# A change to a kernel

A Trainium2 kernel in Tile for eight cores. Each change is traced through the code before it is run; then its result is given, and at the end why.

## The inputs

From the reference program:

~~~python
D_MODEL = 1024
BATCH = 1
SEQ = 1024
DEPTH = 1
RET_HEADS = 4
RET_DK = 128
RET_DV = 256
RET_CHUNK = 128
SWA_HEADS = 8
SWA_KV_HEADS = 2
SWA_DH = 64
WINDOW = 128
D_FF = 4 * D_MODEL
EPS = 1e-6
RET_QK = RET_HEADS * RET_DK
RET_V = RET_HEADS * RET_DV
SWA_Q = SWA_HEADS * SWA_DH
SWA_KV = SWA_KV_HEADS * SWA_DH
IN_SPLITS = (RET_QK, RET_QK, RET_V, RET_V, SWA_Q, SWA_KV, SWA_KV, D_MODEL, D_MODEL)
D_IN = sum(IN_SPLITS)
SPLIT_IDX = tuple(int(i) for i in np.cumsum(IN_SPLITS)[:-1])
MIX_WIDTH = D_MODEL
POOL_WIDTH = MIX_WIDTH // 2
POOL_WINDOWS = (2, 4, 8, 16)
N_POOL_GROUPS = len(POOL_WINDOWS)
POOL_GROUP_WIDTH = POOL_WIDTH // N_POOL_GROUPS
ATTN_WIDTH = MIX_WIDTH - POOL_WIDTH
HEAD_DIM = 64
N_HEADS = ATTN_WIDTH // HEAD_DIM
IN_WIDTH = POOL_WIDTH + 3 * ATTN_WIDTH + N_HEADS
D_FF_2 = 4 * D_MODEL
BLOCK_Q = 128
LN_EPS = 1e-5
NEG_INF = -1e30
ALPHA = float((2.0 * DEPTH) ** 0.25)
BETA = float((8.0 * DEPTH) ** -0.25)
_drawn_inputs = setup_float32
def setup_float32(seed=0):
    out = dict(first_inputs(seed))
    for name, value in second_inputs(seed + 1).items():
        if name != "x":
            out[name + "_2"] = value
    return out
def setup_float32(seed=0):
    import zlib
    import numpy as np
    out = dict(_drawn_inputs(seed))
    spreads = {}
    factors = {'post_mix_norm': 3.557,
     'pre_mlp_norm': 4.133,
     'post_mlp_norm': 4.521,
     'b_f_2': 4.328,
     'pool_scale_2': 3.191,
     'ln2_b_2': 2.667}
    for name, (base, spread) in spreads.items():
        noise = np.random.default_rng([zlib.crc32(name.encode()), seed]).standard_normal(out[name].shape)
        drawn = base * np.exp(spread * noise) if base else spread * noise
        out[name] = __import__('jax').numpy.asarray(drawn.astype(out[name].dtype))
    for name, factor in factors.items():
        out[name] = (out[name] * factor).astype(out[name].dtype)
    return out
def setup_inputs():
    return {k: jnp.asarray(v).astype(jnp.bfloat16) for k, v in setup_float32(0).items()}
~~~

## The kernel

This version passes the check below. Lines that stand in the diff are not repeated here, as marked.

~~~python
import numpy as np
import ml_dtypes
from concourse import mybir
import concourse.bass as bass
BF = mybir.dt.bfloat16
F32 = mybir.dt.float32
AF = mybir.ActivationFunctionType
ALU = mybir.AluOpType
AX = mybir.AxisListType
G8 = [list(range(8))]
EPS = 1e-6
LN_EPS = 1e-5
ALPHA = float(2.0 ** 0.25)
NEG = -1e30
WINS = (2, 4, 8, 16)
def input_shard_spec():
    ax = ("core_a", "core_b", "hbm")
    return {
        "x": (None, ax, None),
        "w_up": (None, None, ax),
        "w_down": (None, ax, None),
        "w_mlp1_2": (None, None, ax),
        "w_mlp2_2": (None, ax, None),
        "sinks": (None, ax),
    }
def _tables():
    bf = ml_dtypes.bfloat16
    i = np.arange(128)
    ident = np.eye(128, dtype=np.float32)
    mqk = np.where(i[None, :] > i[:, None], NEG, 0.0).astype(np.float32)
    mkq = np.ascontiguousarray(mqk.T)
    common = np.concatenate([ident, mqk, mkq], axis=1).astype(bf)
    tri = (i[:, None] <= i[None, :]).astype(np.float32)
    ones = np.ones((128, 128), np.float32)
    fcommon = np.concatenate([tri, ones], axis=1)
    percore_f = np.zeros((8, 128, 131), np.float32)
    percore_b = np.zeros((8, 128, 512 + 1024), np.float32)
    k = np.arange(256)
    dist = i[:, None] + 128 - k[None, :]
    valid = (dist >= 0) & (dist < 128)
    for c in range(8):
        h = c // 2
        lg = np.log(1.0 - 2.0 ** (-5.0 - h))
        dmat = np.where(i[None, :] >= i[:, None], np.exp(-lg * (i[:, None] + 1.0)) * 128 ** -0.5, 0.0)
        percore_f[c, :, :128] = dmat
        percore_f[c, :, 128] = np.exp(lg * (127.0 - i)) * 128 ** -0.5
        percore_f[c, :, 129] = np.exp(lg * (i + 1.0))
        percore_f[c, :, 130] = np.exp(lg * 128.0)
        slope = 2.0 ** (-(c + 1.0))
        tab = np.where(valid, -slope * dist, NEG)
        percore_b[c, :, 0:256] = tab
        tab0 = tab.copy()
        tab0[:, :128] = NEG
        percore_b[c, :, 256:512] = tab0
        for g, w in enumerate(WINS):
            cnt = np.minimum(128.0 * c + i + 1.0, float(w))
            band = ((i[:, None] <= i[None, :]) & (i[:, None] > i[None, :] - w)) / cnt[None, :]
            band = band - ident
            percore_b[c, :, 512 + g * 128:512 + (g + 1) * 128] = band
            if c > 0:
                j = np.arange(16) - 16
                hb = (j[:, None] > i[None, :] - w) / cnt[None, :]
                percore_b[c, (c - 1) * 16:c * 16, 1024 + g * 128:1024 + (g + 1) * 128] = hb
    return common, fcommon, percore_f, percore_b.astype(bf)
def kernel(tc, ins, outs):
    nc = tc.nc
    out = outs[0]
    common, fcommon, percore_f, percore_b = _tables()
    t_common = nc.inline_tensor(common, name="t_common")
    t_fcommon = nc.inline_tensor(fcommon, name="t_fcommon")
    t_pf = nc.inline_tensor(percore_f.reshape(8 * 128, 131), name="t_pf")
    t_pb = nc.inline_tensor(percore_b.reshape(8 * 128, 1536), name="t_pb")
    V, S, P, T = nc.vector, nc.scalar, nc.gpsimd, nc.tensor
    sp = nc.sync
    with tc.sbuf_pool(name="sb", bufs=1) as sb, tc.psum_pool(name="pa", bufs=3) as pa, tc.psum_pool(name="pb", bufs=2) as pb:
        def psA(name, shape=(128, 1024), dt=F32):
            return pa.tile(list(shape), dt, tag="A", name=name)
        def psB(name, shape=(128, 512), dt=F32):
# ... lines 79 to 85 stand in the diff
        V.memset(eps5[:], LN_EPS)
        eps64 = st("eps64", [128, 1], F32)
        V.memset(eps64[:], 4.0 * EPS)
        x0 = st("x0", [128, 1024])
        sp.dma_start(out=x0[:], in_=ins["x"][0])
# ... lines 91 to 151 stand in the diff
        def allgather(name, mine, tag):
            ev = [st(f"{name}{j}", [128, 8] + list(m.shape[1:]), tag=f"{tag}{j}") for j, m in enumerate(mine)]
            with tc.collective(replica_groups=G8, shared_outs=[e[:] for e in ev], sems=len(ev)) as cc:
                for j, (e, m) in enumerate(zip(ev, mine)):
                    n = cc.remote_dma_broadcast_einops(e[:], m[:], remote_sem=cc.sems[j], repeat="R p k t -> S p R k t")
                    cc.wait_inc(cc.sems[j], n, acquire=[e[:]])
            return ev
        def alltoall(name, srcs, dsts):
            with tc.collective(replica_groups=G8, shared_outs=[d[:] for d in dsts], sems=len(dsts)) as cc:
# ... lines 161 to 194 stand in the diff
                for h in range(2):
                    T.matmul(prj[b][:, h * 512:(h + 1) * 512], wq[:, k, b * 128:(b + 1) * 128], xk(k)[:, h * 4:(h + 1) * 4, :], start=(k == 0), stop=(k == 7))
        qT = st("qT", [128, 1024])
        kT = st("kT", [128, 1024])
        qsT = st("qsT", [64, 1024])
        ksT = st("ksT", [64, 1024])
        S.copy(out=qT[:], in_=prj[0][:])
        V.tensor_copy(out=kT[:], in_=prj[1][:])
        S.activation(out=qsT[:], in_=prj[2][0:64, :], func=AF.Copy, scale=0.125)
        V.tensor_copy(out=ksT[:], in_=prj[2][64:128, :])
        vt = st("vt", [128, 8, 128])
        vst = st("vst", [128, 8, 65])
        P.memset(vst[:, :, 64:65], 1.0)
        for r2 in range(4):
            p = psB(f"pv{r2}", (128, 2, 256))
            for rr in range(2):
                for k in range(8):
                    T.matmul(p[:, rr, 0:192], xk(k)[:, 2 * r2 + rr, :], wv[:, k, :], start=(k == 0), stop=(k == 7))
            V.tensor_copy(out=vt[:, 2 * r2:2 * r2 + 2, :], in_=p[:, :, 0:128])
            S.copy(out=vst[:, 2 * r2:2 * r2 + 2, 0:64], in_=p[:, :, 128:192])
        ptile = st("ptile", [128, 8, 128])
        for n4 in range(2):
            p = psB(f"rs{n4}", (128, 4, 128))
            for n in range(4):
                c0 = (n4 * 4 + n) * 128
                T.matmul(p[:, n, :], kT[:, c0:c0 + 128], qT[:, c0:c0 + 128], start=True, stop=True)
            V.tensor_tensor(out=ptile[:, n4 * 4:n4 * 4 + 4, :], in0=p[:], in1=pf[:, 0:128].unsqueeze(1).broadcast_to([128, 4, 128]), op=ALU.mult)
        kdec = st("kdec", [128, 8, 128])
        pk = psB("pk", (128, 8, 128), BF)
        for n in range(8):
            T.transpose(out=pk[:, n, :], in_=kT[:, n * 128:(n + 1) * 128], identity=ident)
        S.activation(out=kdec[:], in_=pk[:], func=AF.Copy, scale=pf[:, 128:129])
        kv = psA("kv", (128, 8, 128))
        for n in range(7):
            T.matmul(kv[:, n, :], kdec[:, n, :], vt[:, n, :], start=True, stop=True)
        stf = st("stf", [128, 7, 128], F32)
        stb = st("stb", [128, 7, 128])
        V.tensor_copy(out=stf[:, 0, :], in_=kv[:, 0, :])
        for n in range(1, 7):
            V.scalar_tensor_tensor(out=stf[:, n, :], in0=stf[:, n - 1, :], scalar=pf[:, 130:131], in1=kv[:, n, :], op0=ALU.mult, op1=ALU.add)
        V.tensor_copy(out=stb[:], in_=stf[:])
        po = psA("po", (128, 8, 128))
        for n in range(8):
            T.matmul(po[:, n, :], ptile[:, n, :], vt[:, n, :], start=True, stop=(n == 0))
            if n:
                T.matmul(po[:, n, :], qT[:, n * 128:(n + 1) * 128], stb[:, n - 1, :], start=False, stop=True)
        o_s = st("o_s", [128, 8, 128])
        V.tensor_scalar(out=o_s[:], in0=po[:], scalar1=pf[:, 129:130], scalar2=None, op0=ALU.mult)
        mx = st("mx", [128, 8], F32)
        nm = st("nm", [128, 8], F32)
        psw = st("psw", [128, 8, 256], tag="uT")
        for i2 in range(2):
            p = psA(f"sw{i2}", (128, 4, 256))
            for ii in range(4):
                i = i2 * 4 + ii
                q_ = qsT[:, i * 128:(i + 1) * 128]
                if i == 0:
                    T.matmul(p[:, ii, :], ident, pbt[:, 256:512], start=True, stop=False)
                    T.matmul(p[:, ii, 128:256], q_, ksT[:, 0:128], start=False, stop=True)
                else:
                    T.matmul(p[:, ii, :], ident, pbt[:, 0:256], start=True, stop=False)
                    T.matmul(p[:, ii, :], q_, ksT[:, (i - 1) * 128:(i + 1) * 128], start=False, stop=True)
            V.tensor_reduce(out=mx[:, i2 * 4:i2 * 4 + 4], in_=p[:], axis=AX.X, op=ALU.max)
            V.tensor_scalar(out=nm[:, i2 * 4:i2 * 4 + 4], in0=mx[:, i2 * 4:i2 * 4 + 4], scalar1=sink[:], scalar2=-1.0, op0=ALU.max, op1=ALU.mult)
            for ii in range(4):
                i = i2 * 4 + ii
                S.activation(out=psw[:, i, :], in_=p[:, ii, :], func=AF.Exp, bias=nm[:, i:i + 1])
        es = st("es", [128, 8], F32)
        S.activation(out=es[:], in_=nm[:], func=AF.Exp, bias=sink[:])
        pswT = st("pswT", [128, 8, 2, 128], tag="pt0")
        for i4 in range(2):
            pt = psB(f"pt{i4}", (128, 4, 2, 128), BF)
            for ii in range(4):
                for j in range(2):
                    T.transpose(out=pt[:, ii, j, :], in_=psw[:, i4 * 4 + ii, j * 128:(j + 1) * 128], identity=ident)
            if i4 == 0:
                V.tensor_copy(out=pswT[:, 0:4], in_=pt[:])
            else:
                S.copy(out=pswT[:, 4:8], in_=pt[:])
        pvs = psA("pvs", (128, 8, 128))
        for i in range(8):
            if i:
                T.matmul(pvs[:, i, 0:65], pswT[:, i, 0, :], vst[:, i - 1, :], start=True, stop=False)
            T.matmul(pvs[:, i, 0:65], pswT[:, i, 1, :], vst[:, i, :], start=(i == 0), stop=True)
        den = st("den", [128, 8], F32)
        V.tensor_tensor(out=den[:], in0=pvs[:, :, 64], in1=es[:], op=ALU.add)
        V.reciprocal(out=den[:], in_=den[:])
        sw_s = st("sw_s", [128, 8, 64])
        V.tensor_tensor(out=sw_s[:], in0=pvs[:, :, 0:64], in1=den[:].unsqueeze(2).broadcast_to([128, 8, 64]), op=ALU.mult)
        sg_s = st("sg_s", [128, 8, 128])
        gt_s = st("gt_s", [128, 8, 256], tag="pt1")
        th = st("th", [128, 2, 128])
        for r2 in range(4):
            p = psB(f"pg{r2}", (128, 2, 256))
            for rr in range(2):
                for k in range(8):
                    T.matmul(p[:, rr, 0:128], xk(k)[:, 2 * r2 + rr, :], wg[:, k, 0:128], start=(k == 0), stop=(k == 7))
# ... lines 292 to 314 stand in the diff
        on = st("on", [128, 1024], tag="xrow")
        for h in range(4):
# ... lines 317 to 326 stand in the diff
        m1 = st("m1", [128, 1024], tag="m1")
        m2 = st("m2", [128, 1024], tag="m2")
        for h in range(2):
            hs = slice(h * 512, (h + 1) * 512)
            for k in range(4):
# ... lines 332 to 341 stand in the diff
            for k in range(8):
                T.matmul(yo[:, hs], mgT[k // 4][:, k % 4, :], wo[:, k, hs], start=(k == 0), stop=(k == 7))
        ss1 = st("ss1", [128, 1], F32)
        S.activation(out=junk[:], in_=yo[:], func=AF.Square, accum_out=ss1[:])
        r1 = st("r1", [128, 1], F32)
        rsqrt(r1[:], ss1[:], 1.0 / 1024, eps6[:])
        x1 = st("x1", [128, 1024], F32, tag="xres0")
        f4 = st("f4t", [128, 1024], F32, tag="f4")
        x1g = st("x1g", [128, 1024], tag="xrow2")
        for h in range(2):
            hs = slice(h * 512, (h + 1) * 512)
# ... lines 353 to 359 stand in the diff
        V.tensor_scalar(out=q2[:], in0=ss2[:], scalar1=1.0 / 1024, scalar2=EPS, op0=ALU.mult, op1=ALU.add)
        c2 = st("c2", [128, 1], F32)
        V.reciprocal(out=c2[:], in_=q2[:])
        def mlp(name, xTm_, wup, wdn, ubias):
            xg_ = allgather(name + "x", xTm_, "xT")
            uT = st(name + "uT", [128, 4, 1024], tag="uT")
            for h in range(2):
# ... lines 367 to 373 stand in the diff
                        S.activation(out=rl[:], in_=pu[f // 2][:, f % 2, :], func=AF.Relu)
# ... lines 375 to 398 stand in the diff
        S.activation(out=junk[:], in_=v1[:], func=AF.Square, accum_out=ss3[:])
        t3 = st("t3", [128, 1], F32)
        V.tensor_scalar(out=t3[:], in0=ss3[:], scalar1=c2[:], scalar2=c2[:], op0=ALU.mult, op1=ALU.mult)
        rsqrt(t3[:], t3[:], 1.0 / 1024, eps6[:])
        V.tensor_tensor(out=t3[:], in0=t3[:], in1=c2[:], op=ALU.mult)
        x2 = st("x2", [128, 1024], F32, tag="xres1")
        f4 = st("f4u", [128, 1024], F32, tag="f4")
        x2b = st("x2b", [128, 1024], tag="xrow")
        for h in range(2):
            hs = slice(h * 512, (h + 1) * 512)
# ... lines 409 to 432 stand in the diff
            return x2T[k // 4][:, k % 4, :]
        pfl = psB("pfl", (128, 8))
        for k in range(8):
            T.matmul(pfl[:], x2k(k), w2b[:, k, 512:520], start=(k == 0), stop=(k == 7))
        fl = st("fl", [128, 8], F32)
        V.tensor_tensor(out=fl[:], in0=pfl[:], in1=bfv[:], op=ALU.add)
        fa = st("fa", [128, 8], F32)
        S.activation(out=fa[:], in_=fl[:], func=AF.Abs)
        S.activation(out=fa[:], in_=fa[:], func=AF.Exp, scale=-1.0)
        S.activation(out=fa[:], in_=fa[:], func=AF.Ln, bias=1.0)
        V.scalar_tensor_tensor(out=lf_s[:].rearrange("p r o -> p (r o)"), in0=fl[:], scalar=0.0, in1=fa[:], op0=ALU.min, op1=ALU.subtract)
        for b in range(3):
            p = psB(f"pq{b}", (128, 8, 64))
            for k in range(8):
                rhs = w2a[:, k, b * 512:(b + 1) * 512] if b < 2 else w2b[:, k, 0:512]
                T.matmul(p[:].rearrange("p r f -> p (r f)"), x2k(k), rhs, start=(k == 0), stop=(k == 7))
            if b == 0:
                S.activation(out=qkv_s[:, :, 0:64], in_=p[:], func=AF.Copy, scale=0.125)
            elif b == 1:
                V.tensor_copy(out=qkv_s[:, :, 64:128], in_=p[:])
            else:
                S.copy(out=qkv_s[:, :, 128:192], in_=p[:])
        qkv_r = st("qkv_r", [128, 8, 192], tag="pt0")
        lf_r = st("lf_r", [128, 8, 1], F32)
        alltoall("a2a3", [qkv_s, lf_s], [qkv_r, lf_r])
        u = st("u", [128, 512])
        pu_ = psB("pu", (128, 512))
        for k in range(8):
            T.matmul(pu_[:], x2k(k), w2c[:, k, :], start=(k == 0), stop=(k == 7))
        V.tensor_copy(out=u[:], in_=pu_[:])
        halo = st("halo", [128, 512])
# ... lines 464 to 469 stand in the diff
        for n in range(1, 8):
            V.tensor_tensor(out=pre[:, n:n + 1], in0=pre[:, n - 1:n], in1=lfr[:, n - 1:n], op=ALU.add)
        pcf = psB("pcf", (128, 8))
        T.matmul(pcf[:], fc[:, 0:128], lfr, start=True, stop=False)
        T.matmul(pcf[:], fc[:, 128:256], pre[:], start=False, stop=True)
        ncf = st("ncf", [128, 8], F32)
        V.tensor_scalar(out=ncf[:], in0=pcf[:], scalar1=-1.0, scalar2=None, op0=ALU.mult)
        ka = st("ka", [128, 8, 72])
        qa = st("qa", [128, 8, 72])
        va = st("va", [128, 8, 65])
        P.memset(va[:, :, 64:65], 1.0)
        P.memset(ka[:, :, 67:72], 1.0)
# ... lines 482 to 488 stand in the diff
        V.tensor_tensor(out=rem[:], in0=ncf[:], in1=ka[:, :, 64], op=ALU.subtract)
        V.tensor_copy(out=ka[:, :, 65], in_=rem[:])
        V.tensor_tensor(out=rem[:], in0=rem[:], in1=ka[:, :, 65], op=ALU.subtract)
        V.tensor_copy(out=ka[:, :, 66], in_=rem[:])
        kTa = st("kTa", [72, 1024], tag="qT")
        qTa = st("qTa", [72, 1024], tag="kT")
        qTb = st("qTb", [72, 1024], tag="qsT")
        ptk = psB("ptk", (128, 8, 128), BF)
        for n in range(8):
            T.transpose(out=ptk[0:72, n, :], in_=ka[:, n, :], identity=ident)
        V.tensor_copy(out=kTa[:], in_=ptk[0:72].rearrange("p a b -> p (a b)"))
        ptq = psB("ptq", (128, 8, 128), BF)
        for n in range(8):
            T.transpose(out=ptq[0:72, n, :], in_=qa[:, n, :], identity=ident)
        S.copy(out=qTa[:], in_=ptq[0:72].rearrange("p a b -> p (a b)"))
        nmx = st("nmx", [128, 8], F32)
        for i in range(8):
            p = psA(f"s{i}")
            w = (i + 1) * 128
            q_ = qTa[:, i * 128:(i + 1) * 128]
            for c0 in range(0, w, 512):
                c1 = min(c0 + 512, w)
                last = c1 == w
                T.matmul(p[:, c0:c1], q_, kTa[:, c0:c1], start=True, stop=not last)
                if last:
                    T.matmul(p[:, i * 128:w], ident, mqk, start=False, stop=True)
            V.tensor_reduce(out=nmx[:, i:i + 1], in_=p[:, 0:w], axis=AX.X, op=ALU.max, negate=True)
        V.tensor_copy(out=qa[:, :, 67], in_=nmx[:])
        rem2 = st("rem2", [128, 8], F32)
        V.tensor_tensor(out=rem2[:], in0=nmx[:], in1=qa[:, :, 67], op=ALU.subtract)
        V.tensor_copy(out=qa[:, :, 68], in_=rem2[:])
        ptq2 = psB("ptq2", (128, 8, 128), BF)
        for n in range(8):
            T.transpose(out=ptq2[0:72, n, :], in_=qa[:, n, :], identity=ident)
        V.tensor_copy(out=qTb[:], in_=ptq2[0:72].rearrange("p a b -> p (a b)"))
        pts = []
        for j in range(8):
            p = psA(f"st{j}")
            w = 1024 - j * 128
            k_ = kTa[:, j * 128:(j + 1) * 128]
            for c0 in range(0, w, 512):
                c1 = min(c0 + 512, w)
                T.matmul(p[:, c0:c1], k_, qTb[:, j * 128 + c0:j * 128 + c1], start=True, stop=(c0 > 0))
                if c0 == 0:
                    T.matmul(p[:, 0:128], ident, mkq, start=False, stop=True)
            ptj = st(f"ptj{j}", [128, w], tag=("vt", "ptile", "kdec", "ksT", "pt1", "stb", "o_s", "sg_s")[j])
            S.activation(out=ptj[:], in_=p[:, 0:w], func=AF.Exp)
            pts.append(ptj)
        pov = psA("pov", (128, 8, 128))
        for i in range(8):
            for j in range(i + 1):
                T.matmul(pov[:, i, 0:65], pts[j][:, (i - j) * 128:(i - j + 1) * 128], va[:, j, :], start=(j == 0), stop=(j == i))
        rec = st("rec", [128, 8], F32)
        V.reciprocal(out=rec[:], in_=pov[:, :, 64])
        at_s = st("at_s", [128, 8, 64])
        V.tensor_tensor(out=at_s[:], in0=pov[:, :, 0:64], in1=rec[:].unsqueeze(2).broadcast_to([128, 8, 64]), op=ALU.mult)
        at_r = st("at_r", [128, 8, 64])
        alltoall("a2a4", [at_s], [at_r])
        dT = st("dT", [128, 4, 128])
        pd = psB("pd", (128, 4, 128))
        for g in range(4):
            gs = slice(g * 128, (g + 1) * 128)
            T.matmul(pd[:, g, :], u[:, gs], pbt[:, 512 + g * 128:640 + g * 128], start=True, stop=False)
            T.matmul(pd[:, g, :], halo[:, gs], pbt[:, 1024 + g * 128:1152 + g * 128], start=False, stop=True)
        V.tensor_copy(out=dT[:], in_=pd[:])
        pp_ = psB("pp", (128, 4, 128))
        plT = st("plT", [128, 4, 128])
# ... lines 556 to 562 stand in the diff
            for k in range(8):
                l = plT[:, k, :] if k < 4 else atT[(k - 4) // 2][:, k % 2, :]
                T.matmul(mix[:, hs], l, wo2[:, k, hs], start=(k == 0), stop=(k == 7))
        def layernorm_stats(name, src_ps, res):
            z = st(name + "z", [128, 1024], F32, tag="f4")
            bs = st(name + "bs", [128, 2, 6], F32)
            for h in range(2):
                hs = slice(h * 512, (h + 1) * 512)
                V.scalar_tensor_tensor(out=z[:, hs], in0=res[:, hs], scalar=ALPHA, in1=src_ps[:, hs], op0=ALU.mult, op1=ALU.add)
                V.bn_stats(out=bs[:, h, :], in_=z[:, hs])
            m = st(name + "m", [128, 2], F32)
            V.bn_aggr(out=m[:], in_=bs[:])
            rs_ = st(name + "rs", [128, 1], F32)
            rsqrt(rs_[:], m[:, 1:2], 1.0, eps5[:])
            return z, m, rs_
        z1, mv1, rs1 = layernorm_stats("ln1", mix, x2)
        x3n = st("x3n", [128, 1024], tag="xrow")
        x3 = st("x3", [128, 1024], F32, tag="xres0")
        x3b = st("x3b", [128, 1024], tag="xrow2")
        V.tensor_scalar(out=x3n[:], in0=z1[:], scalar1=mv1[:, 0:1], scalar2=rs1[:], op0=ALU.subtract, op1=ALU.mult)
# ... lines 583 to 589 stand in the diff
        ob = st("ob", [128, 1024], tag="xrow")
        V.tensor_scalar(out=of[:], in0=z2[:], scalar1=mv2[:, 0:1], scalar2=rs2[:], op0=ALU.subtract, op1=ALU.mult)
        V.tensor_tensor(out=of[:], in0=of[:], in1=l2g[:], op=ALU.mult)
        V.tensor_tensor(out=ob[:], in0=of[:], in1=l2b[:], op=ALU.add)
        oall = st("oall", [128, 8, 1024], tag="r2a")
        with tc.collective(replica_groups=G8, shared_outs=[oall[:]], sems=1) as cc:
            n = cc.remote_dma_broadcast_einops(oall[:], ob[:], remote_sem=cc.sems[0], repeat="R p f -> S p R f")
            cc.wait_inc(cc.sems[0], n, acquire=[oall[:]])
        sp.dma_start(out=out[0].rearrange("(r p) f -> p r f", p=128), in_=oall[:])
~~~

## The check

Each version is built for the chip and then run in the instruction-level simulator with its race detector on. The run must end, and the outputs must be finite and agree with the reference within bounds. A version can fail by a data race, a semaphore race, a deadlock, NaN or inf, wrong values, a read of memory that it has not written, or a refusal by the build. The simulator fills memory that was never written with NaN and refuses most reads of bytes that still belong to an earlier tile. Tile gives a tile its slot at its first write; tiles of one tag take their slots in the order in which the code first writes them, while other ready work may be reordered; a deadlock over slots is found when the kernel is built. The race detector takes semaphore waits and drains, with what follows from them, as order. Queue order serves between TensorE's matmuls and transposes, except in the row-tile case below; on another engine it does not order a compute instruction's write after an earlier compute instruction's read, whatever the distance. It also counts as data races, when nothing orders them, two engines on one PSUM bank and 32-partition quadrant, reads included; two matmuls from different row tiles of one tiling mode into one bank and quadrant; and two Pool instructions in which different Q7 cores both read or both write the same 16 partitions, the cores being counted from each operand's start partition. A wait on an engine's compute instruction covers its earlier compute instructions. Most reads of SBUF or PSUM bytes last written under another tensor's name are refused, padding included.

## Change 1, to the kernel above

~~~diff
--- before.py
+++ after.py
@@ -79,7 +79,17 @@
             return pb.tile(list(shape), dt, tag="B", name=name)
         def st(name, shape, dt=BF, tag=None):
             return sb.tile(list(shape), dt, name=name, tag=tag or name)
-        S.preload_act_table_set("natural_log_exp_and_others")
+        def dep(later, earlier, sync=True):
+            tc.add_manual_dep(later.ins, earlier.ins.name, mybir.DependencyInfo(
+                mybir.DependencyClass.Sync if sync else mybir.DependencyClass.NoSync, mybir.DependencyReason.DATA), reason="order")
+        def load(dst, src, after=None, eng=None):
+            d = (eng or sp).dma_start(out=dst, in_=src)
+            if after is not None:
+                dep(d, after)
+            return d
+        def table_set(name, after):
+            dep(S.preload_act_table_set(name), after, sync=False)
+        S.preload_act_table_set("exp_and_others")
         eps6 = st("eps6", [128, 1], F32)
         V.memset(eps6[:], EPS)
         eps5 = st("eps5", [128, 1], F32)
@@ -91,61 +101,30 @@
         cm = st("cm", [128, 384])
         S.dma_start(out=cm[:], in_=t_common[:])
         ident, mqk, mkq = cm[:, 0:128], cm[:, 128:256], cm[:, 256:384]
-        def bvec(name, src, n=1024, eng=None, tag=None):
+        def bvec(name, src, n=1024, eng=None, tag=None, after=None):
             t = st("bv_" + name, [128, n], tag=tag)
-            (eng or sp).dma_start(out=t[:], in_=src.partition_broadcast(128))
+            load(t[:], src.partition_broadcast(128), after, eng)
             return t
         gpre = bvec("gpre", ins["pre_mix_norm"][0], eng=S)
         pid = sp.partition_id()
         hid = pid // 2
         gid = pid // 4
         w_in = ins["w_in"][0].rearrange("(k p) n -> p k n", p=128)
-        w_qkv = {}
-        def wslice(name, off, n, tile=None, o=0):
-            sp.dma_start(out=tile[:, :, o:o + n], in_=w_in[:, :, bass.ds(off, n)])
         wall = st("wall", [128, 8, 1024], tag="r1")
         wq = wall[:, :, 0:384]
-        wslice("q", hid * 128, 128, wq, 0)
-        wslice("k", hid * 128 + 512, 128, wq, 128)
-        wslice("qs", pid * 64 + 3072, 64, wq, 256)
-        wslice("ks", gid * 64 + 3584, 64, wq, 320)
         wv = wall[:, :, 384:576]
-        wslice("v", pid * 128 + 1024, 128, wv, 0)
-        wslice("vs", gid * 64 + 3712, 64, wv, 128)
         wg = wall[:, :, 576:960]
-        wslice("g", pid * 128 + 2048, 128, wg, 0)
-        wslice("gr", pid * 128 + 3840, 128, wg, 128)
-        wslice("gs", pid * 128 + 4864, 128, wg, 256)
+        def wslice(dst, off, n, o, after=None):
+            load(dst[:, :, o:o + n], w_in[:, :, bass.ds(off, n)], after)
+        wslice(wq, hid * 128, 128, 0)
+        wslice(wq, hid * 128 + 512, 128, 128)
+        wslice(wq, pid * 64 + 3072, 64, 256)
+        wslice(wq, gid * 64 + 3584, 64, 320)
         pf = st("pf", [128, 131], F32)
-        sp.dma_start(out=pf[:], in_=t_pf[bass.ds(pid * 128, 128), :])
         pbt = st("pbt", [128, 1536])
-        sp.dma_start(out=pbt[:], in_=t_pb[bass.ds(pid * 128, 128), :])
         fc = st("fc", [128, 256], F32)
-        sp.dma_start(out=fc[:], in_=t_fcommon[:])
         sinkb = st("sinkb", [128, 1])
-        sp.dma_start(out=sinkb[:], in_=ins["sinks"][0].partition_broadcast(128))
         sink = st("sink", [128, 1], F32)
-        V.tensor_copy(out=sink[:], in_=sinkb[:])
-        wro = st("wro", [128, 8, 1024], tag="r2a")
-        sp.dma_start(out=wro[:], in_=ins["w_ret_out"][0].rearrange("(k p) n -> p k n", p=128))
-        wso = st("wso", [128, 4, 1024], tag="r2b")
-        sp.dma_start(out=wso[:], in_=ins["w_swa_out"][0].rearrange("(k p) n -> p k n", p=128))
-        wo = st("wo", [128, 8, 1024], tag="r2c")
-        sp.dma_start(out=wo[:], in_=ins["w_out"][0].rearrange("(k p) n -> p k n", p=128))
-        gpost = bvec("gpost", ins["post_mix_norm"][0])
-        wup1 = st("wup1", [128, 8, 512])
-        sp.dma_start(out=wup1[:], in_=ins["w_up"][0].rearrange("(k p) n -> p k n", p=128))
-        wdn1 = st("wdn1", [128, 4, 1024])
-        sp.dma_start(out=wdn1[:], in_=ins["w_down"][0].rearrange("(k p) n -> p k n", p=128))
-        gpm = bvec("gpm", ins["pre_mlp_norm"][0])
-        gpo = bvec("gpo", ins["post_mlp_norm"][0])
-        bfv = bvec("bfv", ins["b_f_2"][0], 8)
-        pw = st("pw", [128, 4, 128])
-        sp.dma_start(out=pw[:], in_=ins["pool_w_2"][0].rearrange("g c d -> c g d"))
-        psc = st("psc", [128, 4])
-        sp.dma_start(out=psc[:], in_=ins["pool_scale_2"][0].rearrange("(g p) -> p g", p=128))
-        pscf = st("pscf", [128, 4], F32)
-        V.tensor_copy(out=pscf[:], in_=psc[:])
         def rsqrt(o, i, scale, epst):
             S.activation(out=o, in_=i, func=AF.Ln, scale=scale, bias=epst)
             S.activation(out=o, in_=o, func=AF.Exp, scale=-0.5)
@@ -161,34 +140,61 @@
                 for j, (s_, d) in enumerate(zip(srcs, dsts)):
                     n = cc.remote_dma_broadcast_einops(d[:], s_[:], remote_sem=cc.sems[j], rearrange="R p S f -> S p R f")
                     cc.wait_inc(cc.sems[j], n, acquire=[d[:]])
-        def transpose_rows(name, src, nblk, tag=None):
+        def transpose_rows(name, src, nblk, tag=None, parts=2):
             p = psB(name + "_ps", (128, nblk, 128), BF)
-            h = nblk // 2
+            h = nblk // parts
             res = []
-            for j in range(2):
+            for j in range(parts):
                 t = st(f"{name}{j}", [128, h, 128], tag=f"{tag or name}{j}")
                 for k in range(h):
                     T.transpose(out=p[:, j * h + k, :], in_=src[:, (j * h + k) * 128:(j * h + k + 1) * 128], identity=ident)
-                if j == 0:
-                    V.tensor_copy(out=t[:], in_=p[:, 0:h, :])
+                if j % 2 == 0:
+                    ev = V.tensor_copy(out=t[:], in_=p[:, j * h:(j + 1) * h, :])
                 else:
-                    S.copy(out=t[:], in_=p[:, h:nblk, :])
+                    ev = S.copy(out=t[:], in_=p[:, j * h:(j + 1) * h, :])
                 res.append(t)
+            res.append(ev)
             return res
         junk = st("junk", [128, 1024], tag="junk")
         ss = st("ss", [128, 1], F32)
         S.activation(out=junk[:], in_=x0[:], func=AF.Square, accum_out=ss[:])
         xg = st("xg", [128, 1024], F32, tag="f4")
         V.tensor_tensor(out=xg[:], in0=x0[:], in1=gpre[:], op=ALU.mult)
+        nhalf = st("nhalf", [128, 1], F32)
+        P.memset(nhalf[:], -0.5)
         r0 = st("r0", [128, 1], F32)
-        rsqrt(r0[:], ss[:], 1.0 / 1024, eps6[:])
+        P.tensor_scalar(out=r0[:], in0=ss[:], scalar1=1.0 / 1024, scalar2=EPS, op0=ALU.mult, op1=ALU.add)
+        P.tensor_tensor(out=r0[:], in0=r0[:], in1=nhalf[:], op=ALU.pow)
         xn = st("xn", [128, 1024], tag="xrow")
         V.tensor_scalar(out=xn[:], in0=xg[:], scalar1=r0[:], scalar2=None, op0=ALU.mult)
-        xTm = transpose_rows("xTm", xn, 8)
+        *xTm, m0 = transpose_rows("xTm", xn, 8, parts=4)
         xT = allgather("xT", xTm, "xT")
         def xk(k):
-            return xT[k // 4][:, :, k % 4, :]
-        S.preload_act_table_set("exp_and_others")
+            return xT[k // 2][:, :, k % 2, :]
+        wslice(wv, pid * 128 + 1024, 128, 0, m0)
+        wslice(wv, gid * 64 + 3712, 64, 128, m0)
+        load(sinkb[:], ins["sinks"][0].partition_broadcast(128), m0)
+        V.tensor_copy(out=sink[:], in_=sinkb[:])
+        load(pf[:], t_pf[bass.ds(pid * 128, 128), :], m0)
+        load(pbt[:], t_pb[bass.ds(pid * 128, 128), :], m0)
+        wslice(wg, pid * 128 + 2048, 128, 0, m0)
+        wslice(wg, pid * 256 + 3840, 256, 128, m0)
+        wro = st("wro", [128, 8, 1024], tag="r2a")
+        wso = st("wso", [128, 4, 1024], tag="r2b")
+        wo = st("wo", [128, 8, 1024], tag="r2c")
+        w_ = ins["w_swa_out"][0].rearrange("(k p) n -> p k n", p=128)
+        load(wso[:], w_, m0)
+        w_ = ins["w_ret_out"][0].rearrange("(k p) n -> p k n", p=128)
+        load(wro[:, 0:4], w_[:, 0:4], m0)
+        load(wro[:, 4:8], w_[:, 4:8], m0)
+        gpost = bvec("gpost", ins["post_mix_norm"][0], after=m0)
+        gpm = bvec("gpm", ins["pre_mlp_norm"][0], after=m0)
+        gpo = bvec("gpo", ins["post_mlp_norm"][0], after=m0)
+        bfv = bvec("bfv", ins["b_f_2"][0], 8, after=m0)
+        load(fc[:], t_fcommon[:], m0)
+        w_ = ins["w_out"][0].rearrange("(k p) n -> p k n", p=128)
+        load(wo[:, 0:4], w_[:, 0:4], m0)
+        load(wo[:, 4:8], w_[:, 4:8], m0)
         prj = [psA(f"prj{b}") for b in range(3)]
         for k in range(8):
             for b in range(3):
@@ -292,23 +298,23 @@
             t = st(f"th{r2}", [128, 2, 128], tag=f"th{r2 % 2}")
             S.activation(out=t[:], in_=p[:, :, 0:128], func=AF.Tanh, scale=0.5)
             V.scalar_tensor_tensor(out=sg_s[:, 2 * r2:2 * r2 + 2, :], in0=t[:], scalar=1.0, in1=p[:, :, 0:128], op0=ALU.add, op1=ALU.mult)
+        o_r = st("o_r", [128, 8, 128])
+        sw_r = st("sw_r", [128, 8, 64])
+        sg_r = st("sg_r", [128, 8, 128])
+        alltoall("a2a1", [o_s, sg_s, sw_s], [o_r, sg_r, sw_r])
         for r2 in range(4):
             p = psB(f"pgt{r2}", (128, 2, 256))
             for rr in range(2):
                 for k in range(8):
                     T.matmul(p[:, rr, :], xk(k)[:, 2 * r2 + rr, :], wg[:, k, 128:384], start=(k == 0), stop=(k == 7))
-            S.activation(out=gt_s[:, 2 * r2:2 * r2 + 2, :], in_=p[:], func=AF.Tanh, scale=0.5)
-        S.preload_act_table_set("natural_log_exp_and_others")
-        o_r = st("o_r", [128, 8, 128])
-        sw_r = st("sw_r", [128, 8, 64])
-        sg_r = st("sg_r", [128, 8, 128])
+            lt = S.activation(out=gt_s[:, 2 * r2:2 * r2 + 2, :], in_=p[:], func=AF.Tanh, scale=0.5)
+        table_set("natural_log_exp_and_others", lt)
         gt_r = st("gt_r", [128, 8, 256], tag="pt0")
-        alltoall("a2a1", [o_s, sw_s, sg_s], [o_r, sw_r, sg_r])
         alltoall("a2a2", [gt_s], [gt_r])
         bst = st("bst", [128, 4, 6], F32)
         mv = st("mv", [128, 4, 2], F32)
         for h in range(4):
-            V.bn_stats(out=bst[:, h, :], in_=o_r[:, 2 * h:2 * h + 2, :])
+            mB = V.bn_stats(out=bst[:, h, :], in_=o_r[:, 2 * h:2 * h + 2, :])
             V.bn_aggr(out=mv[:, h, :], in_=bst[:, h, :])
         rst = st("rst", [128, 4], F32)
         rsqrt(rst[:], mv[:, :, 1], 4.0, eps64[:])
@@ -317,10 +323,19 @@
             V.tensor_scalar(out=on[:, h * 256:(h + 1) * 256], in0=o_r[:, 2 * h:2 * h + 2, :], scalar1=mv[:, h, 0:1], scalar2=rst[:, h:h + 1], op0=ALU.subtract, op1=ALU.mult)
         ret = st("ret", [128, 1024], tag="xrow2")
         V.tensor_tensor(out=ret[:], in0=on[:], in1=sg_r[:].rearrange("p r f -> p (r f)"), op=ALU.mult)
-        retT = transpose_rows("retT", ret, 8, tag="rowT")
-        swT = transpose_rows("swT", sw_r[:].rearrange("p r f -> p (r f)"), 4)
+        wup1 = st("wup1", [128, 8, 512])
+        load(wup1[:], ins["w_up"][0].rearrange("(k p) n -> p k n", p=128), mB)
+        wdn1 = st("wdn1", [128, 4, 1024])
+        load(wdn1[:], ins["w_down"][0].rearrange("(k p) n -> p k n", p=128), mB)
+        wo2 = st("wo2", [128, 8, 1024], tag="r1")
+        w_ = ins["w_out_2"][0].rearrange("(k p) n -> p k n", p=128)
+        load(wo2[:, 0:4], w_[:, 0:4], mB)
+        load(wo2[:, 4:8], w_[:, 4:8], mB)
+        *retT, _ = transpose_rows("retT", ret, 8, tag="rowT")
+        *swT, _ = transpose_rows("swT", sw_r[:].rearrange("p r f -> p (r f)"), 4)
         sgm = st("sgm", [128, 8, 256], tag="uT")
         V.tensor_scalar(out=sgm[:], in0=gt_r[:], scalar1=0.5, scalar2=0.5, op0=ALU.mult, op1=ALU.add)
+        sgf = sgm[:].rearrange("p r f -> p (r f)")
         yr = psA("yr")
         ys = psA("ys")
         mg = st("mg", [128, 1024], tag="xrow")
@@ -332,10 +347,10 @@
                 T.matmul(ys[:, hs], swT[k // 2][:, k % 2, :], wso[:, k, hs], start=(k == 0), stop=(k == 3))
             for k in range(8):
                 T.matmul(yr[:, hs], retT[k // 4][:, k % 4, :], wro[:, k, hs], start=(k == 0), stop=(k == 7))
-            V.tensor_tensor(out=m2[:, hs].rearrange("p (r f) -> p r f", f=128), in0=ys[:, hs].rearrange("p (r f) -> p r f", f=128), in1=sgm[:, 4 * h:4 * h + 4, 128:256], op=ALU.mult)
-            V.tensor_tensor(out=m1[:, hs].rearrange("p (r f) -> p r f", f=128), in0=yr[:, hs].rearrange("p (r f) -> p r f", f=128), in1=sgm[:, 4 * h:4 * h + 4, 0:128], op=ALU.mult)
+            V.tensor_tensor(out=m2[:, hs], in0=ys[:, hs], in1=sgf[:, 1024 + h * 512:1536 + h * 512], op=ALU.mult)
+            V.tensor_tensor(out=m1[:, hs], in0=yr[:, hs], in1=sgf[:, h * 512:512 + h * 512], op=ALU.mult)
             V.tensor_tensor(out=mg[:, hs], in0=m1[:, hs], in1=m2[:, hs], op=ALU.add)
-        mgT = transpose_rows("mgT", mg, 8, tag="rowT")
+        *mgT, _ = transpose_rows("mgT", mg, 8, tag="rowT")
         yo = psA("yo")
         for h in range(2):
             hs = slice(h * 512, (h + 1) * 512)
@@ -353,7 +368,21 @@
             V.scalar_tensor_tensor(out=f4[:, hs], in0=yo[:, hs], scalar=r1[:], in1=gpost[:, hs], op0=ALU.mult, op1=ALU.mult)
             V.tensor_tensor(out=x1[:, hs], in0=f4[:, hs], in1=x0[:, hs], op=ALU.add)
             V.tensor_tensor(out=x1g[:, hs], in0=x1[:, hs], in1=gpm[:, hs], op=ALU.mult)
-        x1T = transpose_rows("x1T", x1g, 8, tag="mT")
+        *x1T, mC = transpose_rows("x1T", x1g, 8, tag="mT", parts=4)
+        w2 = ins["w_in_2"][0].rearrange("(k p) n -> p k n", p=128)
+        w2a = st("w2a", [128, 8, 1024], tag="r2a")
+        w2b = st("w2b", [128, 8, 520], tag="r2b")
+        w2c = st("w2c", [128, 8, 512], tag="r2c")
+        load(w2b[:], w2[:, :, 1536:2056], mC)
+        load(w2a[:, 0:4], w2[:, 0:4, 512:1536], mC)
+        load(w2a[:, 4:8], w2[:, 4:8, 512:1536], mC)
+        load(w2c[:], w2[:, :, 0:512], mC)
+        pw = st("pw", [128, 4, 128])
+        load(pw[:], ins["pool_w_2"][0].rearrange("g c d -> c g d"), mC)
+        psc = st("psc", [128, 4])
+        load(psc[:], ins["pool_scale_2"][0].rearrange("(g p) -> p g", p=128), mC)
+        pscf = st("pscf", [128, 4], F32)
+        V.tensor_copy(out=pscf[:], in_=psc[:])
         ss2 = st("ss2", [128, 1], F32)
         S.activation(out=junk[:], in_=x1[:], func=AF.Square, accum_out=ss2[:])
         q2 = st("q2", [128, 1], F32)
@@ -367,7 +396,7 @@
                 pu = [psA(f"{name}u{h}{a}", (128, 2, 512)) for a in range(2)]
                 for k in range(8):
                     for f in range(4):
-                        T.matmul(pu[f // 2][:, f % 2, :], wup[:, k, f * 128:(f + 1) * 128], xg_[k // 4][:, h * 4:(h + 1) * 4, k % 4, :], start=(k == 0), stop=(k == 7))
+                        T.matmul(pu[f // 2][:, f % 2, :], wup[:, k, f * 128:(f + 1) * 128], xg_[k // 2][:, h * 4:(h + 1) * 4, k % 2, :], start=(k == 0), stop=(k == 7))
                 for f in range(4):
                     rl = st(f"{name}rl{f}", [128, 512], tag=f"rl{f}")
                     if ubias is None:
@@ -375,24 +404,24 @@
                     else:
                         S.activation(out=rl[:], in_=pu[f // 2][:, f % 2, :], func=AF.Relu, bias=ubias[:, f:f + 1])
                     V.tensor_tensor(out=uT[:, f, h * 512:(h + 1) * 512], in0=rl[:], in1=rl[:], op=ALU.mult)
-            part = [st(f"{name}pt{c}", [128, 8, 512], tag=f"pt{c}") for c in range(2)]
-            recv = [st(f"{name}rv{c}", [128, 8, 512], tag=f"xT{c}") for c in range(2)]
-            for c in range(2):
-                for s2 in range(4):
-                    p = psA(f"{name}d{c}{s2}", (128, 2, 512))
-                    for s in range(2):
+            part = [st(f"{name}pt{c}", [128, 8, 256], tag=f"pt{c}") for c in range(4)]
+            recv = [st(f"{name}rv{c}", [128, 8, 256], tag=f"xT{c}") for c in range(4)]
+            v = psA(name + "v")
+            for c in range(4):
+                cs = slice(c * 256, (c + 1) * 256)
+                for s4 in range(2):
+                    p = psA(f"{name}d{c}{s4}", (128, 4, 256))
+                    for s in range(4):
+                        so = (s4 * 4 + s) * 128
                         for f in range(4):
-                            so = (s2 * 2 + s) * 128
-                            T.matmul(p[:, s, :], uT[:, f, so:so + 128], wdn[:, f, c * 512:(c + 1) * 512], start=(f == 0), stop=(f == 3))
-                    if s2 % 2 == 0:
-                        V.tensor_copy(out=part[c][:, s2 * 2:s2 * 2 + 2, :], in_=p[:])
-                    else:
-                        S.copy(out=part[c][:, s2 * 2:s2 * 2 + 2, :], in_=p[:])
+                            T.matmul(p[:, s, :], uT[:, f, so:so + 128], wdn[:, f, cs], start=(f == 0), stop=(f == 3))
+                    V.tensor_copy(out=part[c][:, s4 * 4:s4 * 4 + 2, :], in_=p[:, 0:2])
+                    S.copy(out=part[c][:, s4 * 4 + 2:s4 * 4 + 4, :], in_=p[:, 2:4])
             alltoall(name + "rs", part, recv)
-            v = psA(name + "v")
-            for c in range(2):
+            for c in range(4):
+                cs = slice(c * 256, (c + 1) * 256)
                 for r in range(8):
-                    T.matmul(v[:, c * 512:(c + 1) * 512], ident, recv[c][:, r, :], start=(r == 0), stop=(r == 7))
+                    T.matmul(v[:, cs], ident, recv[c][:, r, :], start=(r == 0), stop=(r == 7))
             return v
         v1 = mlp("ma", x1T, wup1, wdn1, None)
         ss3 = st("ss3", [128, 1], F32)
@@ -409,24 +438,11 @@
             V.scalar_tensor_tensor(out=f4[:, hs], in0=v1[:, hs], scalar=t3[:], in1=gpo[:, hs], op0=ALU.mult, op1=ALU.mult)
             V.tensor_tensor(out=x2[:, hs], in0=f4[:, hs], in1=x1[:, hs], op=ALU.add)
             V.tensor_copy(out=x2b[:, hs], in_=x2[:, hs])
-        x2T = transpose_rows("x2T", x2b, 8, tag="rowT")
-        w2 = ins["w_in_2"][0].rearrange("(k p) n -> p k n", p=128)
-        w2a = st("w2a", [128, 8, 1024], tag="r2a")
-        sp.dma_start(out=w2a[:], in_=w2[:, :, 512:1536])
-        wo2 = st("wo2", [128, 8, 1024], tag="r1")
-        sp.dma_start(out=wo2[:], in_=ins["w_out_2"][0].rearrange("(k p) n -> p k n", p=128))
-        w2b = st("w2b", [128, 8, 520], tag="r2b")
-        sp.dma_start(out=w2b[:], in_=w2[:, :, 1536:2056])
-        w2c = st("w2c", [128, 8, 512], tag="r2c")
-        sp.dma_start(out=w2c[:], in_=w2[:, :, 0:512])
-        wup2 = st("wup2", [128, 8, 512], tag="wup1")
-        sp.dma_start(out=wup2[:], in_=ins["w_mlp1_2"][0].rearrange("(k p) n -> p k n", p=128))
-        wdn2 = st("wdn2", [128, 4, 1024], tag="wdn1")
-        sp.dma_start(out=wdn2[:], in_=ins["w_mlp2_2"][0].rearrange("(k p) n -> p k n", p=128))
-        l1g = bvec("l1g", ins["ln1_g_2"][0], tag="bv_gpre")
-        l1b = bvec("l1b", ins["ln1_b_2"][0], tag="bv_gpost")
-        l2g = bvec("l2g", ins["ln2_g_2"][0], tag="bv_gpm")
-        l2b = bvec("l2b", ins["ln2_b_2"][0], tag="bv_gpo")
+        *x2T, _ = transpose_rows("x2T", x2b, 8, tag="rowT")
+        l1g = bvec("l1g", ins["ln1_g_2"][0], tag="bv_gpre", after=mC)
+        l1b = bvec("l1b", ins["ln1_b_2"][0], tag="bv_gpost", after=mC)
+        l2g = bvec("l2g", ins["ln2_g_2"][0], tag="bv_gpm", after=mC)
+        l2b = bvec("l2b", ins["ln2_b_2"][0], tag="bv_gpo", after=mC)
         qkv_s = st("qkv_s", [128, 8, 192], tag="stf")
         lf_s = st("lf_s", [128, 8, 1], F32)
         def x2k(k):
@@ -464,6 +480,8 @@
         with tc.collective(replica_groups=G8, shared_outs=[halo[:]], sems=1) as cc:
             n = cc.remote_dma_broadcast_einops(halo[:], u[112:128, :], remote_sem=cc.sems[0], repeat="R p f -> S (R p) f")
             cc.wait_inc(cc.sems[0], n, acquire=[halo[:]])
+        wup2 = st("wup2", [128, 8, 512], tag="wup1")
+        wdn2 = st("wdn2", [128, 4, 1024], tag="wdn1")
         lfr = lf_r[:].rearrange("p r o -> p (r o)")
         pre = st("pre", [128, 8], F32)
         V.memset(pre[:, 0:1], 0.0)
@@ -482,7 +500,9 @@
         P.memset(qa[:, :, 64:72], 0.0)
         P.memset(qa[:, :, 64:67], 1.0)
         P.tensor_copy(out=qa[:, :, 0:64], in_=qkv_r[:, :, 0:64])
-        V.tensor_copy(out=ka[:, :, 0:64], in_=qkv_r[:, :, 64:128])
+        mD = V.tensor_copy(out=ka[:, :, 0:64], in_=qkv_r[:, :, 64:128])
+        load(wup2[:], ins["w_mlp1_2"][0].rearrange("(k p) n -> p k n", p=128), mD)
+        load(wdn2[:], ins["w_mlp2_2"][0].rearrange("(k p) n -> p k n", p=128), mD)
         P.tensor_copy(out=va[:, :, 0:64], in_=qkv_r[:, :, 128:192])
         rem = st("rem", [128, 8], F32)
         V.tensor_copy(out=ka[:, :, 64], in_=ncf[:])
@@ -556,7 +576,7 @@
         for g in range(4):
             T.matmul(pp_[:, g, :], pw[:, g, :], dT[:, g, :], start=True, stop=True)
             S.activation(out=plT[:, g, :], in_=pp_[:, g, :], func=AF.Copy, scale=pscf[:, g:g + 1])
-        atT = transpose_rows("atT", at_r[:].rearrange("p r f -> p (r f)"), 4)
+        *atT, _ = transpose_rows("atT", at_r[:].rearrange("p r f -> p (r f)"), 4)
         mix = psA("mix")
         for h in range(2):
             hs = slice(h * 512, (h + 1) * 512)
@@ -583,7 +603,7 @@
         V.tensor_tensor(out=x3[:], in0=x3n[:], in1=l1g[:], op=ALU.mult)
         V.tensor_tensor(out=x3[:], in0=x3[:], in1=l1b[:], op=ALU.add)
         V.tensor_copy(out=x3b[:], in_=x3[:])
-        x3T = transpose_rows("x3T", x3b, 8, tag="mT")
+        *x3T, _ = transpose_rows("x3T", x3b, 8, tag="mT", parts=4)
         v2 = mlp("mb", x3T, wup2, wdn2, None)
         z2, mv2, rs2 = layernorm_stats("ln2", v2, x3)
         of = st("of", [128, 1024], F32, tag="xres1")
~~~

### Trace

1. The diff, hunk by hunk.
 - Helpers `dep`, `load` and `table_set` appear, and the first table set becomes `exp_and_others`.
 - The weight loads move behind marker instructions `m0`, `mB`, `mC` and `mD`; `wg`'s gate columns change offset.
 - `transpose_rows` gains `parts` and returns a marker. `xT`/`mT` become four tiles.
 - The first rsqrt moves to Pool.
 - a2a1 moves ahead of the gate projection.
 - `sgf` replaces two strided gate views.
 - The MLP's `part`/`recv` go from 2 × 512 to 4 × 256 columns.
 - `w2*`, `wo2`, `wup2`, `wdn2` and the small vectors move.

2. Unpacking: does every caller allow for the appended `ev`? The calls for xTm, retT, swT, mgT, x1T, x2T, atT and x3T all use a starred target, so no tile list carries an instruction. With `parts=4`, h = 2. Part 0 fills blocks 0,1; part 1 fills 2,3; part 3 fills 6,7. `xk(5)` gives `xT[2][:, :, 1, :]`, which is block 5. The MLP uses `xg_[k // 2]` and `k % 2`. retT, mgT and x2T stay at two parts with `k // 4`, and swT and atT (nblk 4) with h = 2. The indices agree.

3. The transpose bank: `p` is 8 × 128 bf16 = 2 KiB, one bank. Transposes 2,3 write it while V reads blocks 0,1, and S reads 2,3 while V may read 4,5. Is that a bank conflict? Pairs on different engines within one tensor are ordered by the tracker of bank overlap, so the four parts serialize. A bf16 transpose clears bits but nothing accumulates here, and each pair of 2-byte slots is an aligned word (runs of 128).

4. Gate columns. The input offsets are 512, 1024, 2048, 3072, 3584, 3712, 3840, 4864. The old form fetched 128 at `pid*128+3840` and 128 at `pid*128+4864`; the new one fetches 256 at `pid * 256 + 3840`. Core 0 holds gate columns 0..255, core 3 holds 768..1023, core 4 holds 1024..1279 and core 7 holds 1792..2047. After a2a2, `gt_r[:, r, f]` is gate column 256r+f. Flat, columns 0..1023 belong to the retention gate and 1024..2047 to the window gate. `m1` takes `sgf[:, h*512:512+h*512]` and multiplies `yr`; `m2` takes `1024 + h*512` and multiplies `ys`. For h = 1 that is 512..1023 and 1536..2047. Correct.

5. a2a1's lists are `[o_s, sg_s, sw_s]` and `[o_r, sg_r, sw_r]`: both were permuted alike, with widths 128, 128, 64. `sg_s` is filled in the preceding loop.

6. Pool rsqrt. `ss` comes from the Square accumulator; Pool forms ss/1024 + EPS, then r0 to the power `nhalf`. All operands are [128,1] fp32 in SBUF, so PSUM is not involved. Every operand starts at partition 0, so each Q7 core meets only its own 16 partitions. Tile supplies the semaphore between the two instructions. `nhalf` is written by `P.memset(nhalf[:], -0.5)` first. Is `ALU.pow` accepted for a Pool `tensor_tensor`? The Trainium skill does not say; this stays a residual risk. The value is the wanted one.

7. Table sets. Square, Copy, Tanh and Exp run before the switch. Ln first appears in `rsqrt(rst...)`. With a2a1 earlier, that Ln might be scheduled before `lt`, while the active set lacks Ln. The Trainium skill's ScalarE page says a compiler pass puts a load before each activation that needs one, so this would cost time rather than values. An Exp that lands late is covered by the log-exp set.

8. Moved loads: who writes before the first read? `wv` and `wg` are loaded after the allgather in the code and before `pv`/`pg`; the four `wq` slices stay ahead of `prj`. `sinkb` precedes the copy to `sink`, `pf`/`pbt` precede `ptile` and `sw`, `bfv` and `fc` precede `fl` and `pcf`. `wro` and `wo` halves 0:4 and 4:8 cover all eight blocks. `w2a` is covered likewise, and `pw`, `psc` come before `pp`. `wup2`/`wdn2` are filled after `mD` and read in the second MLP. No read lacks its writer.

9. Slots and markers: can a load wait on a marker that needs the load?
 - `m0` is the last xTm copy and needs only `x0`, `gpre`, `cm` and Pool's work.
 - `mB` needs `o_r`; a2a1 needs wq, wv, the first 128 columns of wg, and the tables, all tied to `m0` at most.
 - `wo2` reuses `r1`, freed by the last `pgt` matmul, which does not need `wup1`, `wdn1` or `wo2`.
 - `mC` needs `yo`, hence `wro`, `wso`, `wo`. The `w2a/b/c` loads wait for exactly those slots, free by then.
 - `l2b` waits for `gpo`, last read in the x2 loop, and is coded after it.
 - `mD` needs `qkv_r`; `wup1`/`wdn1` are released by the first MLP.
 
 No cycle appears. If the SP queue stalls at one such load, later loads wait behind work that does not need them.

10. `mx`/`mb` collectives: four sems each, one per tile, with `cc.wait_inc(cc.sems[j], n, ...)` against its own destination. No two transfers share a count. Summed over the collectives, sems go from 19 to 29, far below 256.

11. MLP down projection: `p` is (128,4,256) fp32, 4 KiB, two banks. s = 0,1 lie in bank 0 and s = 2,3 in bank 1. V reads `p[:, 0:2]` and S reads `p[:, 2:4]`, so they touch different banks. The `start` of s = 1 clears bits in bank 0 after s = 0 has finished f = 3; the data stays. `part[c]` rows 0,1 and 2,3 for s4 = 0, then 4,5 and 6,7.

12. `v = psA(...)` now precedes the eight `d` tiles, with three slots in tag A. Would it hold a slot or reorder? The slot comes at first write, which follows all `d` writes, so at most the same three slots rotate. In the sum, c = 0 and c = 1 share a bank. c = 0 runs r = 0..7, then c = 1 starts and clears only bits. Interleaving would lose sums, but these writes go to one bank of one tensor, where two TensorE instructions keep queue order. c = 2,3 use the other bank.

13. Space: `xT` 2 × 8 KiB becomes 4 × 4 KiB; `pt` 2 × 8 KiB becomes 4 × 4 KiB (`pswT`, `gt_r` and `gt_s` are 4 KiB and fit). `xTm` and `mT` keep their sums. `nhalf` adds one small tile. Growth is negligible.

14. Weighing: no certain fault was found. The riskiest new accesses are the pairs of 256-column groups in one bank of `v`, closed by the completed `for r in range(8)` group before the next `start`, and the marker-bound reloads, closed by the acyclic chains of step 9. What remains is acceptance of Pool `pow` and of the manual dependencies. The forecast is a pass.

Verdict before the run: it passes the check (chance of passing: 77 in 100).

### Result

The version deadlocked.

~~~text
concourse.bass_interp.DeadlockException: Deadlock detected!
Tile r1_762 (needed by I-763, InstActivation from kernel.py::129) is waiting for a slot of tag 'r1' (without tag= or offset=, a tile's tag is its name) of pool 'sb' (bufs=1); all of that tag's slots are held by wo2_668.
If the tiles on a line above must be live at the same time, raise bufs= for their tag or give some of them another tag.
Core 0, ins I-764, InstActivation from kernel.py::130 deadlocked waiting for instruction I-763, InstActivation from kernel.py::129 to complete in instruction I-764
Core 0, ins I-768, InstTensorScalarPtr from kernel.py::368 deadlocked waiting for instruction I-764, InstActivation from kernel.py::130 to complete in instruction I-768
Core 0, ins I-769, InstTensorTensor from kernel.py::369 deadlocked waiting for instruction I-768, InstTensorScalarPtr from kernel.py::368 to complete in instruction I-769
Core 0, ins I-770, InstTensorTensor from kernel.py::370 deadlocked waiting for instruction I-769, InstTensorTensor from kernel.py::369 to complete in instruction I-770
Core 0, ins I-771, InstTensorScalarPtr from kernel.py::368 deadlocked waiting for instruction I-764, InstActivation from kernel.py::130 to complete in instruction I-771
Core 0, ins I-771, InstTensorScalarPtr from kernel.py::368 deadlocked waiting for instruction I-768, InstTensorScalarPtr from kernel.py::368 to start in instruction I-771
Core 0, ins I-772, InstTensorTensor from kernel.py::369 deadlocked waiting for instruction I-771, InstTensorScalarPtr from kernel.py::368 to complete in instruction I-772
Core 0, ins I-773, InstTensorTensor from kernel.py::370 deadlocked waiting for instruction I-772, InstTensorTensor from kernel.py::369 to complete in instruction I-773
Core 0, ins I-776, InstMatmult from kernel.py::150 deadlocked waiting for instruction I-770, InstTensorTensor from kernel.py::370 to complete in instruction I-776
Core 0, ins I-777, InstMatmult from kernels/tile_own_ed156e
~~~

## Trying a fix

The message says that `r1_762`, first written by I-763 (the Ln in `rsqrt`), waits for the one slot of tag `r1`, held by `wo2_668`. `r1 = st("r1", [128, 1], F32)` has no tag, so its name puts it in the slot of `wall` and `wo2`. Before the change the order was `wall`, `r1`, `wo2`. The change moved `wo2` and its two loads ahead of `r1`, behind `mB`. `wo2` is read by `mix`, which needs `x2`, hence `x1` and `r1`: a cycle. I-764 is the Exp; I-768 to I-773 are the `f4`, `x1` and `x1g` operations of both halves; I-776 is a transpose for `x1T`. The text is cut at I-777. The repair can separate the statistic from `wo2`. A tag for `r1` keeps the early load. No other printed name shows this slip.

~~~diff
--- before.py
+++ after.py
@@ -359,5 +359,5 @@
         ss1 = st("ss1", [128, 1], F32)
         S.activation(out=junk[:], in_=yo[:], func=AF.Square, accum_out=ss1[:])
-        r1 = st("r1", [128, 1], F32)
+        r1 = st("r1", [128, 1], F32, tag="r1_stat")
         rsqrt(r1[:], ss1[:], 1.0 / 1024, eps6[:])
         x1 = st("x1", [128, 1024], F32, tag="xres0")
~~~

With its own tag `r1` never waits for `wo2`, while `wo2` waits only for `wall`, whose last reads are the `pgt` matmuls. The cost is one padded fp32 column, so a space failure is unlikely. The other reloads follow the last reads of the tiles they replace. What the deadlock may have hidden is a refusal of Pool `pow`, a race in the four-part transposes or MLP, or wrong values; the recounted indices and banks speak against these. Chance of passing: 80 in 100.

The patched version passed the check.

The run confirms that a separate tag for the statistic cures the fault, and that no other error of the change fails this check; the patched version was not run on a chip. All of change 1 stays, the early `wo2` load included, for one small extra slot. It adds no order. The forecast's "`wo2` waits only for `wall`" holds for the slot alone: both loads also wait for `mB`.

## Why change 1 failed

The deciding rule is Tile's: tiles of one tag are first written in code order, and with `bufs=1` each must be released before the next is first written. The helper's `tag=tag or name` makes a tile's name a tag like any other, so an untagged tile can join a tag that others name explicitly.

Before the change the `wo2` load stood after `x2T`, past the statistic's last read as `scalar=r1[:]`, so the shared slot passed on without a cycle.

On a chip. The build stops while the instructions are being ordered, so no program exists and nothing reaches a chip.

The trace in hindsight. Step 9 went wrong: "`wo2` reuses `r1`, freed by the last `pgt` matmul", then "No cycle appears." It assumed that `wall` and `wo2` were the tag's only tiles. It checked when `wo2` gets the slot, but not who asks for it next while `wo2` holds it.

Both `r1 = st("r1", [128, 1], F32)` and `tag=tag or name` are printed, so a list of the tag's tiles in the new code order would have shown the third. Step 8 checked writers before readers for the moved loads, which cannot expose a slot held too long.

Step 10's "`mx`/`mb`" should read `ma`/`mb`; its counts of 19 and 29 recount correctly. Step 14 named the groups in `v` and the reloads of step 9 as riskiest and closed the latter with the incomplete chain. The passing run of the patched version shows that neither the groups in `v` nor Pool `pow` fails the check.

To carry over. When a tile's first write is moved earlier within its tag, by a load or otherwise, list every tile of that tag in the new order, including those whose tag defaults to their name. With `bufs=1`, check that no tile behind the moved one is needed by any instruction that writes or reads the moved one; with more slots, check the tiles that must wait for its slot.
